# Gathering tokens by matmul for the first expert only, one-ahead token loads for every later expert, and slot clearing moved into the dense layer

A Trainium2 kernel in raw Bass, reviewed for correctness before it was run.

## The reference

~~~python
import jax, jax.numpy as jnp
from jax import lax
import numpy as np
D_MODEL = 1024
BATCH = 1
SEQ = 256
DEPTH = 2
MIX_WIDTH = D_MODEL
A_HEADS = 8
A_HEAD_DIM = 64
IDX_HEADS = 8
IDX_DIM = 64
TOPK_MAX = 256
Q_BLOCK = 128
B_HEADS = 4
B_KEY_DIM = 64
B_VAL_DIM = 128
GATE_RANK = 16
GATE_TAU = 16.0
CHUNK = 64
D_FF = 2816
N_EXPERTS = 8
TOP_K_EXPERTS = 2
MOE_BLOCK = 256
N_DENSE = (DEPTH + 1) // 2
N_MOE = DEPTH // 2
DN_ALPHA = (2 * DEPTH) ** 0.25
DN_BETA = (8 * DEPTH) ** -0.25
NORM_EPS = 1e-5
A_Q_W = A_HEADS * A_HEAD_DIM
A_K_W = A_HEAD_DIM
A_V_W = A_HEAD_DIM
I_Q_W = IDX_HEADS * IDX_DIM
I_K_W = IDX_DIM
I_W_W = IDX_HEADS
B_Q_W = B_HEADS * B_KEY_DIM
B_K_W = B_HEADS * B_KEY_DIM
B_V_W = B_HEADS * B_VAL_DIM
B_G_W = B_HEADS * B_VAL_DIM
B_A_W = GATE_RANK
SEG_WIDTHS = (A_Q_W, A_K_W, A_V_W, I_Q_W, I_K_W, I_W_W, B_Q_W, B_K_W, B_V_W, B_G_W, B_A_W)
VALUE_SEGS = (2, 8)
PROJ_WIDTH = A_Q_W + A_K_W + A_V_W + I_Q_W + I_K_W + I_W_W + B_Q_W + B_K_W + B_V_W + B_G_W + B_A_W
kernel_name = 'hybrid_dsa_gla_deepnorm_moe'
def _split_points():
    pts, acc = [], 0
    for w in SEG_WIDTHS[:-1]:
        acc += w
        pts.append(acc)
    return pts
def layer_norm(x, g, b):
    xf = x.astype(jnp.float32)
    mu = jnp.mean(xf, axis=-1, keepdims=True)
    var = jnp.mean(jnp.square(xf - mu), axis=-1, keepdims=True)
    y = (xf - mu) * lax.rsqrt(var + NORM_EPS) * g.astype(jnp.float32) + b.astype(jnp.float32)
    return y.astype(x.dtype)
def rms_norm(x, g):
    xf = x.astype(jnp.float32)
    y = xf * lax.rsqrt(jnp.mean(jnp.square(xf), axis=-1, keepdims=True) + NORM_EPS)
    return (y * g.astype(jnp.float32)).astype(x.dtype)
def alibi_slopes(n):
    return jnp.exp2(-8.0 * jnp.arange(1, n + 1, dtype=jnp.float32) / n)
def dsa_attention(q, k, v, q_idx, k_idx, w_idx):
    bsz, L = q.shape[0], q.shape[1]
    k_top = min(TOPK_MAX, L // 4)
    n_blocks = L // Q_BLOCK
    slopes = alibi_slopes(A_HEADS)
    key_pos = jnp.arange(L)
    scale = A_HEAD_DIM ** -0.5
    idx_scale = IDX_DIM ** -0.5
    k_idx_f = k_idx.astype(jnp.float32)
    gather = jax.vmap(lambda table, ids: table[ids])
    def block(i):
        t0 = i * Q_BLOCK
        qb = lax.dynamic_slice_in_dim(q, t0, Q_BLOCK, axis=1)
        qib = lax.dynamic_slice_in_dim(q_idx, t0, Q_BLOCK, axis=1)
        wib = lax.dynamic_slice_in_dim(w_idx, t0, Q_BLOCK, axis=1)
        qpos = t0 + jnp.arange(Q_BLOCK)
        s_idx = jnp.einsum('bthd,bsd->bths', qib.astype(jnp.float32), k_idx_f) * idx_scale
        scores = jnp.einsum('bth,bths->bts', wib.astype(jnp.float32), jax.nn.relu(s_idx))
        causal = key_pos[None, :] <= qpos[:, None]
        scores = jnp.where(causal[None], scores, -jnp.inf)
        _, sel = lax.top_k(scores, k_top)
        k_sel = gather(k, sel)
        v_sel = gather(v, sel)
        dist = (qpos[None, :, None] - sel).astype(jnp.float32)
        logits = jnp.einsum('bthd,btkd->bthk', qb, k_sel).astype(jnp.float32) * scale
        logits = logits - slopes[None, None, :, None] * dist[:, :, None, :]
        logits = jnp.where((dist >= 0)[:, :, None, :], logits, -jnp.inf)
        p = jax.nn.softmax(logits, axis=-1)
        return jnp.einsum('bthk,btkd->bthd', p.astype(v.dtype), v_sel)
    outs = lax.map(block, jnp.arange(n_blocks))
    return outs.transpose(1, 0, 2, 3, 4).reshape(bsz, L, A_HEADS * A_HEAD_DIM)
def gla(q, k, v, log_a):
    bsz, L = q.shape[0], q.shape[1]
    nc = L // CHUNK
    def to_chunks(z):
        return z.astype(jnp.float32).reshape(bsz, nc, CHUNK, B_HEADS, -1).transpose(1, 0, 3, 2, 4)
    qc = to_chunks(q) * (B_KEY_DIM ** -0.5)
    kc, vc, gc = to_chunks(k), to_chunks(v), to_chunks(log_a)
    tri = jnp.tril(jnp.ones((CHUNK, CHUNK), dtype=bool))
    def step(state, inp):
        qi, ki, vi, gi = inp
        b = jnp.cumsum(gi, axis=2)
        b_last = b[:, :, -1:, :]
        inter = jnp.einsum('bhtd,bhde->bhte', qi * jnp.exp(b), state)
        diff = b[:, :, :, None, :] - b[:, :, None, :, :]
        decay = jnp.exp(jnp.where(tri[None, None, :, :, None], diff, -jnp.inf))
        attn = jnp.einsum('bhtd,bhsd,bhtsd->bhts', qi, ki, decay)
        out = inter + jnp.einsum('bhts,bhse->bhte', attn, vi)
        new_state = jnp.exp(b_last)[:, :, 0, :, None] * state + \
            jnp.einsum('bhsd,bhse->bhde', ki * jnp.exp(b_last - b), vi)
        return new_state, out
    init = jnp.zeros((bsz, B_HEADS, B_KEY_DIM, B_VAL_DIM), jnp.float32)
    _, outs = lax.scan(step, init, (qc, kc, vc, gc))
    return outs.transpose(1, 0, 3, 2, 4).reshape(bsz, L, B_HEADS, B_VAL_DIM).astype(q.dtype)
def hybrid_mixer(h, w_in, w_a2, b_a, gla_g, w_out):
    bsz, L, _ = h.shape
    proj = h @ w_in
    aq, ak, av, iq, ik, iw, bq, bk, bv, bg, ba = jnp.split(proj, _split_points(), axis=-1)
    y_a = dsa_attention(
        aq.reshape(bsz, L, A_HEADS, A_HEAD_DIM), ak, av,
        iq.reshape(bsz, L, IDX_HEADS, IDX_DIM), ik, iw * (IDX_HEADS ** -0.5))
    log_a = jax.nn.log_sigmoid((ba @ w_a2 + b_a).astype(jnp.float32)) / GATE_TAU
    o = gla(bq.reshape(bsz, L, B_HEADS, B_KEY_DIM), bk.reshape(bsz, L, B_HEADS, B_KEY_DIM),
            bv.reshape(bsz, L, B_HEADS, B_VAL_DIM), log_a.reshape(bsz, L, B_HEADS, B_KEY_DIM))
    o = rms_norm(o, gla_g) * jax.nn.silu(bg.reshape(bsz, L, B_HEADS, B_VAL_DIM))
    y = jnp.concatenate([y_a, o.reshape(bsz, L, B_HEADS * B_VAL_DIM)], axis=-1)
    return y @ w_out
def swiglu(h, w_gate, w_up, w_down):
    return (jax.nn.silu(h @ w_gate) * (h @ w_up)) @ w_down
def moe_swiglu(h, w_router, b_router, we_gate, we_up, we_down):
    bsz, L, d = h.shape
    n_tok = bsz * L
    xf = h.reshape(n_tok, d)
    logits = (xf @ w_router + b_router).astype(jnp.float32)
    top_val, top_idx = lax.top_k(logits, TOP_K_EXPERTS)
    gates = jax.nn.softmax(top_val, axis=-1)
    n_assign = n_tok * TOP_K_EXPERTS
    e_flat = top_idx.reshape(-1)
    tok_flat = jnp.repeat(jnp.arange(n_tok, dtype=jnp.int32), TOP_K_EXPERTS)
    g_flat = gates.reshape(-1)
    order = jnp.argsort(e_flat)
    e_sorted = e_flat[order]
    counts = jnp.bincount(e_flat, length=N_EXPERTS)
    padded = ((counts + MOE_BLOCK - 1) // MOE_BLOCK) * MOE_BLOCK
    start = jnp.cumsum(counts) - counts
    pstart = jnp.cumsum(padded) - padded
    pend = pstart + padded
    dest = pstart[e_sorted] + (jnp.arange(n_assign) - start[e_sorted])
    n_blocks = -(-n_assign // MOE_BLOCK) + N_EXPERTS
    n_rows = n_blocks * MOE_BLOCK
    buf_tok = jnp.zeros((n_rows,), jnp.int32).at[dest].set(tok_flat[order])
    buf_gate = jnp.zeros((n_rows,), jnp.float32).at[dest].set(g_flat[order])
    blk_expert = jnp.minimum(
        jnp.searchsorted(pend, jnp.arange(n_blocks) * MOE_BLOCK, side='right'), N_EXPERTS - 1)
    def run_block(args):
        toks, gts, e = args
        y = swiglu(xf[toks], we_gate[e], we_up[e], we_down[e])
        return y * gts[:, None].astype(y.dtype)
    yb = lax.map(run_block, (buf_tok.reshape(n_blocks, MOE_BLOCK),
                             buf_gate.reshape(n_blocks, MOE_BLOCK), blk_expert))
    out = jax.ops.segment_sum(yb.reshape(n_rows, d), buf_tok, num_segments=n_tok)
    return out.reshape(bsz, L, d)
def setup_inputs(seed: int = 0) -> dict:
    key = jax.random.key(seed)
    ks = jax.random.split(key, 20)
    f32 = jnp.float32
    nrm = lambda k, shape: jax.random.normal(k, shape, f32)
    col_scale = jnp.concatenate([
        jnp.full((w,), DN_BETA if i in VALUE_SEGS else 1.0, f32) for i, w in enumerate(SEG_WIDTHS)])
    return {
        'x': nrm(ks[0], (BATCH, SEQ, D_MODEL)),
        'c': nrm(ks[1], (BATCH, D_MODEL)),
        'w_in': nrm(ks[2], (DEPTH, D_MODEL, PROJ_WIDTH)) * (D_MODEL ** -0.5) * col_scale,
        'w_a2': nrm(ks[3], (DEPTH, GATE_RANK, B_HEADS * B_KEY_DIM)) * (GATE_RANK ** -0.5),
        'b_a': 0.1 * nrm(ks[4], (DEPTH, B_HEADS * B_KEY_DIM)),
        'gla_norm_g': 1.0 + 0.1 * nrm(ks[5], (DEPTH, B_VAL_DIM)),
        'w_out': nrm(ks[6], (DEPTH, MIX_WIDTH, D_MODEL)) * (MIX_WIDTH ** -0.5) * DN_BETA,
        'w_mod': nrm(ks[7], (DEPTH, D_MODEL, 6 * D_MODEL)) * (D_MODEL ** -0.5) * 0.1,
        'b_mod': 0.01 * nrm(ks[8], (DEPTH, 6 * D_MODEL)),
        'ln_g': 1.0 + 0.1 * nrm(ks[9], (DEPTH, 2, D_MODEL)),
        'ln_b': 0.02 * nrm(ks[10], (DEPTH, 2, D_MODEL)),
        'ffn_w_gate': nrm(ks[11], (N_DENSE, D_MODEL, D_FF)) * (D_MODEL ** -0.5),
        'ffn_w_up': nrm(ks[12], (N_DENSE, D_MODEL, D_FF)) * (D_MODEL ** -0.5),
        'ffn_w_down': nrm(ks[13], (N_DENSE, D_FF, D_MODEL)) * (D_FF ** -0.5) * DN_BETA,
        'w_router': nrm(ks[14], (N_MOE, D_MODEL, N_EXPERTS)) * (D_MODEL ** -0.5),
        'b_router': 0.01 * nrm(ks[15], (N_MOE, N_EXPERTS)),
        'moe_w_gate': nrm(ks[16], (N_MOE, N_EXPERTS, D_MODEL, D_FF)) * (D_MODEL ** -0.5),
        'moe_w_up': nrm(ks[17], (N_MOE, N_EXPERTS, D_MODEL, D_FF)) * (D_MODEL ** -0.5),
        'moe_w_down': nrm(ks[18], (N_MOE, N_EXPERTS, D_FF, D_MODEL)) * (D_FF ** -0.5) * DN_BETA,
    }
def reference(x, c, w_in, w_a2, b_a, gla_norm_g, w_out, w_mod, b_mod, ln_g, ln_b,
              ffn_w_gate, ffn_w_up, ffn_w_down, w_router, b_router,
              moe_w_gate, moe_w_up, moe_w_down):
    c_act = jax.nn.silu(c)
    for l in range(DEPTH):
        mod = (c_act @ w_mod[l] + b_mod[l])[:, None, :]
        sh1, sc1, g1, sh2, sc2, g2 = jnp.split(mod, 6, axis=-1)
        h = x * (1.0 + sc1) + sh1
        y = hybrid_mixer(h, w_in[l], w_a2[l], b_a[l], gla_norm_g[l], w_out[l])
        x = layer_norm(DN_ALPHA * x + (1.0 + g1) * y, ln_g[l, 0], ln_b[l, 0])
        h = x * (1.0 + sc2) + sh2
        if l % 2 == 0:
            j = l // 2
            y = swiglu(h, ffn_w_gate[j], ffn_w_up[j], ffn_w_down[j])
        else:
            j = l // 2
            y = moe_swiglu(h, w_router[j], b_router[j], moe_w_gate[j], moe_w_up[j], moe_w_down[j])
        x = layer_norm(DN_ALPHA * x + (1.0 + g2) * y, ln_g[l, 1], ln_b[l, 1])
    return x
_drawn_inputs = setup_inputs
def setup_inputs(seed=0):
    import zlib
    import numpy as np
    out = dict(_drawn_inputs(seed))
    spreads = {}
    factors = {'b_a': 4.067, 'b_mod': 2.701, 'b_router': 21.744}
    for name, (base, spread) in spreads.items():
        noise = np.random.default_rng([zlib.crc32(name.encode()), seed]).standard_normal(out[name].shape)
        drawn = base * np.exp(spread * noise) if base else spread * noise
        out[name] = __import__('jax').numpy.asarray(drawn.astype(out[name].dtype))
    for name, factor in factors.items():
        out[name] = (out[name] * factor).astype(out[name].dtype)
    return out
~~~

## The kernel before

This version passed the check below.

Parts that the change does not touch are left out, as marked.

~~~python
from contextlib import ExitStack
import concourse.bass as bass
from concourse import mybir
F32 = mybir.dt.float32
F32R = mybir.dt.float32r
I32 = mybir.dt.int32
ALU = mybir.AluOpType
ACT = mybir.ActivationFunctionType
AX = mybir.AxisListType
P = 128
D = 1024
KT = D // P
T = 256
TT = T // P
DEPTH = 2
A_HEADS = 8
TOPK = min(256, T // 4)
B_HEADS = 4
B_DV = 128
RANK = 16
D_FF = 2816
FC = 256
STEPS = D_FF // FC
NE = 8
CHUNK_AT = (0, 1024, 2048)
CHUNK_W = (1024, 1024, 768)
TILES = (8, 8, 6)
HALF = [w // 4 for w in CHUNK_W]
WMAX = 1024
NRAW = 14
GROUPS = 3
SLOTS = GROUPS * 32
PASSES = -(-T // SLOTS)
GU_AT, DOWN_AT = (None, 0, 12, 24), (8, 20, 32)
PER_EXPERT, FIRST = 35, 8
PER_PAIR = 2 * PER_EXPERT
ROWS = (PASSES * NE + 1) * SLOTS
FREE = 8
LAST1, LAST2 = NE // 2 - 1, PASSES * NE // 2 - 1
UNITC = 256
ALPHA = (2 * DEPTH) ** 0.25
EPS = 1e-5
NEG = -1.0e30
FILL = -1.0e38
TAKEN = -3.0e38
SQ = 64 ** -0.5
BLK = 32
NBLK = P // BLK
AQ, AK, AV, IQ, IK, IW, BQ, BK, BV, BG, BA = 0, 512, 576, 640, 1152, 1216, 1224, 1480, 1736, 2248, 2760
U_BQ, U_BA, U_BK, U_IQ0, U_IQ1, U_KEYS, U_AQ0, U_AQ1, U_BV0, U_BV1, U_BG0, U_BG1 = range(12)
W_IN_UNITS = [(BQ, 256), (BA - RANK, 2 * RANK), (BK, 256), (IQ, 256), (IQ + 256, 256), (IK, 72), (AQ, 256), (AQ + 256, 256),
              (BV, 256), (BV + 256, 256), (BG, 256), (BG + 256, 256)]
NIN = len(W_IN_UNITS)
W_OUT_ORDER = (0, 2, 1, 3)
NU = NIN + len(W_OUT_ORDER)
PLAIN = 2
NSPLIT = NU - PLAIN
KW = 200
MODS = [(0, 2), (0, 3), (0, 4), (1, 0), (1, 1), (1, 3), (1, 4), (0, 5), (1, 2), (1, 5)]
FIRST_MOD = 2
GATES = {2: 0, 9: 1, 10: 2, 11: 3}
MOD_ROWS = [(m + FIRST_MOD, l, a, k) for m, (l, a) in enumerate(MODS) for k in range(KT)]
ROWS_DENSE, ROWS_MIX1 = 24, 64
ROWS_AT_STEP = (0, 5, 5, 5, 5, 4, 4, 4, 4, 4, 0)
MOD_AT_STEP = {3: 5, 5: 6, 6: 7, 8: 8}
FIRST_ROWS = [(1, k) for k in range(4)] + [(a, k + 4 * a) for k in range(4) for a in (1, 0)] + [(0, k) for k in range(4, 8)]
X_AFTER = (9, 11)
HF0, HF1, YC0, YC1, X0 = range(5)
NROWBUF = X0 + 8
HF, YC = [HF0, HF1], [YC0, YC1]
ROW_BUF = (YC + YC + YC + HF + [YC0, X0 + 4, X0 + 2, X0 + 3] + HF + [X0 + i for i in range(8)] + HF
           + (HF + YC) * 10
           + YC + HF + [YC0, X0 + 6, X0 + 4, X0 + 5] + HF + [X0 + i for i in range(4)] + HF)
PT_BANK = (6, 7, 0, 1, 3, 0)
TOKEN_BANK = {1: ((1, 2), (4, 5)), 2: ((0, 1), (2, 3)), 3: ((1, 2), (0, 3))}
KT_ORDER = (4, 5, 6, 7, 0, 1, 2, 3)
YT_BANK, YT_PAIR = (6, 7, 0, 3), (2, 3, 0, 1)
HEAD_GROUPS = [(0, range(p, 8, 2), 128) for p in range(2)] + [(1, range(g + p, g + p + 4, 2), 256) for g in (0, 4) for p in range(2)]
NG = len(HEAD_GROUPS)
def hybrid_decoder(nc, x, c, w_in, w_a2, b_a, gla_norm_g, w_out, w_mod, b_mod, ln_g, ln_b,
# ... lines 81 to 83 left out
    with ctx:
# ... lines 85 to 94 left out
        def sem(name):
            return ctx.enter_context(nc.semaphore(name))
# ... lines 97 to 215 left out
        slots = nc.dram_tensor("slots", [ROWS, D], F32, kind="Internal").ap()
# ... lines 217 to 225 left out
            for l in range(DEPTH)]
        u_at = [over - 48 * 1024, over - 40 * 1024, over - 8 * 1024, hidT_at]
        uh_at = [over - 32 * 1024, over - 24 * 1024, over - 16 * 1024]
        u_raw = [place(f"u_raw{i}", [P, KT, UNITC], at=at) for i, at in enumerate(u_at)]
        u_low = [place(f"u_low{i}", [P, KT, UNITC], F32R, at=at) for i, at in enumerate(u_at)]
        u_high = [place(f"u_high{i}", [P, KT, UNITC], F32R, at=at) for i, at in enumerate(uh_at)]
        raw_at = [over + 8192 * i for i in (0, 1, 2, 3, 6, 7, 8, 9, -6, -5, -4, -3, -2, -1)]
        assert over + 80 * 1024 <= end
        raw_w = [place(f"raw_w{i}", [P, 2, WMAX], at=raw_at[i]) for i in range(NRAW)]
        one_P = place("one_P", [P, TT, 2, SLOTS], at=over + 40 * 1024)
        heT = [place(f"heT{i}", [P, GROUPS, 8, 32], at=hidT_at + 3072 * i) for i in range(2)]
        he = place("he", [P, GROUPS, 256], at=hidT_at + 8192)
        xg = place("xg", [P, 2, GROUPS, KT, 32], at=hTH_at)
        y_sum = place("y_sum", [P, D], at=hTL_at)
        x_rows = place("x_rows", [P, GROUPS, 256], at=hTL_at + 4096)
        last_G = place("last_G", [P, TT, GROUPS, P], at=rows_at)
        gate3_half = place("gate3_half", [P, 512], at=hfull_at + 6144)
        back = [[place(f"back{t}_{j}", [P, D], at=over + (32 + 8 * t + 4 * j) * 1024) for j in range(2)] for t in range(TT)]
        last_S = place("last_S", [P, GROUPS, T], at=hTH_at)
# ... lines 245 to 247 left out
        XB, XB_ORDER = ((4, 5), (6, 3)), ((0, 0), (1, 0), (1, 1), (0, 1))
        gate3_row = mod_acc[0]
        bank = [ctx.enter_context(nc.psum_tensor(f"bank{i}", [P, 512], F32)) for i in range(8)]
# ... lines 251 to 273 left out
        def gate_up_in(q):
# ... lines 275 to 277 left out
            return raw_g[b][:], raw_u[b][:]
        def mm3(out_ap, aH, aL, bH, bL, first, last):
            nc.tensor.matmul(out_ap, aH, bH, start=first, stop=False)
            nc.tensor.matmul(out_ap, aH, bL, start=False, stop=False)
# ... lines 282 to 291 left out
        def unit_landed(l, u):
            return 16 * sum(len(unit_parts(i, v)) for i in range(l + 1) for v in range(NU)
                            if v % 4 == u % 4 and (i < l or v <= u))
        def landed(first, g, ends):
            total = 0
            for i in range(first, g + 1, NRAW):
# ... lines 298 to 301 left out
            return total
        def slot_landed(pr, n, ends):
            g = FIRST + n
            return pr * landed(g, g + PER_PAIR - NRAW, False) + landed(g % NRAW, g, ends)
        @block.sync
        def _(sp):
            for i, (a, k) in enumerate(FIRST_ROWS):
                sp.dma_start(mod_first[:, k, a * D:(a + 1) * D], w_mod[0, k * P:(k + 1) * P, a * D:(a + 1) * D]).then_inc(mod_ld[i], 16)
                if i == 0:
                    sp.dma_start(c_col[:], c.rearrange("a (j p) -> p (a j)", p=P), allow_slow_non_contiguous=True).then_inc(s["c_ld"], 16)
                if i in X_AFTER:
                    t = X_AFTER.index(i)
                    sp.dma_start(x_sb[:, t, :], x[0, t * P:(t + 1) * P, :]).then_inc(s["x_ld"], 16)
            def load_mod_rows(*rows):
                for n in rows:
                    m, l, a, k = MOD_ROWS[n]
# ... lines 318 to 333 left out
                    if n == ROWS_DENSE:
                        sp.wait_ge(s["hT_L"], 4)
                        sp.wait_ge(s["f_gu"], 2)
                        sp.wait_ge(s["x_ln"], 2)
                    if n == ROWS_MIX1:
# ... lines 339 to 341 left out
            def unit_load(l, u):
                if u >= 4:
                    sp.wait_ge(s["proj"], l * NU + u - 3)
                elif l:
                    if u < 2:
                        sp.wait_ge(s["f_guL"], 2 * (STEPS - 2))
                    elif u == 2:
                        sp.wait_ge(s["f_gu"], 2 * (STEPS - 1))
                    else:
                        sp.wait_ge(s["f_d"], 4 * STEPS)
                for src, at in unit_parts(l, u):
                    sp.dma_start(u_raw[u % 4][:, :, at:at + src.shape[-1]], src.rearrange("(k p) f -> p k f", p=P))\
# ... lines 354 to 400 left out
            def load_down(e, pr, n, c):
                for a in (1, 0, *range(2, TILES[c] // 2)):
# ... lines 403 to 406 left out
                    sp.dma_start(raw_w[i][:].rearrange("p j d -> p (j d)"),
                                 md[e, first:first + 256, :].rearrange("(p j) d -> p (j d)", j=2)).then_inc(m_ld[i], 16)
            def expert_loads(e, pr, par, following):
                n = par * PER_EXPERT
                for cc in (1, 2, 3):
# ... lines 412 to 438 left out
        def _(pool):
# ... lines 440 to 447 left out
            pool.dma_start(wr[:], w_router[0].rearrange("(k p) e -> p k e", p=P)).then_inc(s["small_ld"], 16)
            pool.dma_start(br_row[:], b_router[0:1, :].broadcast_to([P, NE])).then_inc(s["small_ld"], 16)
            link(pool.memset(ident[:], 0.0))
            link(pool.affine_select(out=ident[:], in_=ident[:], compare_op=ALU.not_equal, fill=1.0, base=0,
# ... lines 452 to 477 left out
            def norm_power(ph):
                for t in range(TT):
                    pool.wait_ge(s["mv"], ph * TT + t + 1)
                    link(pool.tensor_scalar(veps[:, t:t + 1], mv[:, t, 1:2], EPS, None, ALU.add))
                    rows = pool.tensor_tensor(rstd[:, t:t + 1], veps[:, t:t + 1], half_neg[:, 0:1], ALU.pow)
                    if ph < 3:
                        link(rows)
                        rows = pool.tensor_scalar(shift_n[:, t:t + 1], mv[:, t, 0:1], rstd[:, t:t + 1], -1.0, ALU.mult, ALU.mult)
                    rows.then_inc(s["rstd"], 1)
            def gate_bias(l, a, row):
                pool.dma_start(row[:], b_mod[l:l + 1, a * D:(a + 1) * D].broadcast_to([P, D])).then_inc(s["brow_ld"], 16)
            def clear_slots(first, end):
                for E in range(first, end):
                    if E:
                        pool.wait_ge(s["zeroed"], 16 * E)
                    rows = slice((E + 1) * SLOTS, (E + 2) * SLOTS)
                    pool.dma_start(slots[rows, :].rearrange("r (a c) -> r a c", a=4),
                                   zeros[0:SLOTS, :].unsqueeze(1).broadcast_to([SLOTS, 4, 256])).then_inc(s["zeroed"], 16)
            def mixer(l):
                link(pool.memset(wa2[:], 0.0))
                for q in range(4):
                    pool.dma_start(wa2[BLK * q + RANK:BLK * (q + 1), :], w_a2[l]).then_inc(s["wa2_ld"], 16)
                pool.memset(qfP[:], 0.0)
                pool.memset(qxP[:], 0.0).then_inc(s["pads"], 1)
                if l:
                    pool.wait_ge(s["x_ln"], 4)
                load_rows(2 * l)
                pool.dma_start(gnorm[:], gla_norm_g[l:l + 1, :].broadcast_to([P, B_DV])).then_inc(s["gn_ld"], 16)
                pool.wait_ge(s["lg_ps"], NG * l + 2)
                if l:
                    clear_slots(16, PASSES * NE)
                else:
                    clear_slots(0, 8)
                for t in range(TT):
                    pool.wait_ge(s["ssq"], l * TT + t + 1)
                    link(pool.tensor_scalar(rms[:, t, :], ssq[:, t, :], 1.0 / B_DV, EPS, ALU.mult, ALU.add))
                    pool.tensor_tensor(rms[:, t, :], rms[:, t, :], half_neg[:, 4:8], ALU.pow).then_inc(s["rms"], 1)
            pool.wait_ge(s["mod_sum"], 2)
            gate_bias(0, 2, g_row)
            mixer(0)
            norm_power(0)
            gate_bias(0, 5, g_row)
            pool.wait_ge(s["x_ln"], 2)
            load_rows(1)
            pool.wait_ge(s["f_gu"], 2 * STEPS - 2)
            clear_slots(8, 16)
            norm_power(1)
            gate_bias(1, 2, g_row)
            mixer(1)
            pool.wait_ge(s["mod_ps"], 10)
            gate_bias(1, 5, gate3_row)
            norm_power(2)
            pool.wait_ge(s["zeroed"], 16 * PASSES * NE)
            pool.wait_ge(s["xsplit"], 4)
            pool.wait_ge(s["row_to"], 1)
# ... lines 533 to 547 left out
        def _(act):
            A = nc.scalar.activation
# ... lines 550 to 556 left out
            def conv_unit(l, u):
# ... lines 558 to 560 left out
                elif l:
                    act.wait_ge(s["f_gu"], 2 * (STEPS - 1))
                dst, src = u_high[(u - PLAIN) % 3], u_raw[u % 4]
                if u == U_KEYS:
                    A(dst[:, :, 0:P], src[:, :, 0:P], ACT.Copy).then_inc(s["wH"], 1)
                else:
                    A(dst[:], src[:], ACT.Copy).then_inc(s["wH"], 1)
            def evacuate(l, u):
                b = bank[4 + u % 2]
# ... lines 570 to 577 left out
                elif u == U_KEYS:
                    A(ikP[0:64, 0, :], b[64:128, 0:T], ACT.Copy)
                    A(ikP[64:128, 1, :], b[64:128, 0:T], ACT.Copy)
                    own = b[:, T:T + 144].rearrange("p (t h) -> p t h", t=2)
                    A(iw[:], own[:, :, 0:8], ACT.Copy, scale=8 ** -0.5).then_inc(s["ik"], 1)
                    A(akP[0:64, 0, :], b[0:64, 0:T], ACT.Copy)
                    A(akP[64:128, 1, :], b[0:64, 0:T], ACT.Copy)
# ... lines 585 to 598 left out
            def high_of_tokens(ph):
                for h in ((1, 0) if ph else (0, 1)):
                    if ph and h:
                        act.wait_ge(s["hfull_a"], ph * KT)
                    else:
                        act.wait_ge(s["hfull"], ph * KT + (KT if ph else 4 * h + 4))
                    A(hT_H[:, 4 * h:4 * h + 4, :], hfull[:, 4 * h:4 * h + 4, :], ACT.Copy).then_inc(s["hT_H"], 1)
            def normalise(ph):
                for t in range(TT):
# ... lines 608 to 640 left out
            def prob_copy(l, g):
                act.wait_ge(s["pt_ps"], l * NG + g + 1)
                dst = pT0[:, 4 * g:4 * g + 4, :] if g < 2 else pT1[:, 4 * (g - 2):4 * (g - 2) + 4, :]
                A(dst, bank[PT_BANK[g]][:].rearrange("p (a b) -> p a b", a=4), ACT.Copy).then_inc(s["pt_sb"], 1)
            def mixer(l):
                conv_unit(l, U_BK)
# ... lines 647 to 663 left out
                for k in range(NG):
                    act.wait_ge(s["idx_ps"], l * NG + k + 1)
                    if k >= 2:
                        act.wait_ge(s["idxacc"], l * NG + k - 1)
                    A(relu[k % 2][:], bank[k % 4][:], ACT.Relu).then_inc(s["relu"], 1)
                act.wait_ge(s["at_ps"], 3 * l + 3)
                A(at_sb[:, 2, :], bank[2][:], ACT.Copy).then_inc(s["at_sb"], 1)
                conv_unit(l, U_BV0)
                evacuate(l, U_AQ0)
# ... lines 673 to 696 left out
                for i, b in enumerate(YT_BANK):
                    act.wait_ge(s["yT_ps"], 4 * l + i + 1)
                    k = 2 * YT_PAIR[i]
                    A(hT_H[:, k:k + 2, :], bank[b][:].rearrange("p (a t) -> p a t", a=2), ACT.Copy).then_inc(s["yT_H"], 1)
                    if i == 1:
                        conv_unit(l, NIN + 2)
                conv_unit(l, NIN + 3)
            mixer(0)
            def dense_conv_gu(q):
# ... lines 706 to 708 left out
                else:
                    act.wait_ge(s["f_gu"], 2 * (q - 1))
                for i, k in enumerate("gu"):
                    act.wait_ge(f_ld[k][2 if q == 2 else b], 16 if q == 2 else 16 * (q // 2 + q % 2))
                    A(gu_H[b][:, :, i * FC:(i + 1) * FC], gate_up_in(q)[i], ACT.Copy).then_inc(s["f_guH"], 1)
            normalise(0)
            high_of_tokens(1)
            def dense_conv_d(q, dst):
                act.wait_ge(f_ld["d"][q % 2], 16 * (q // 2 + 1))
                for j in range(2):
                    if 1 <= q < STEPS - 1:
                        act.wait_ge(s["f_d"], 4 * q)
                    A(dst[:, j, :], raw_d[q % 2][:, j, :], ACT.Copy).then_inc(s["f_dH"], 1)
            def hidden_high(t, b, dst):
                A(dst[:, t], bank[b][:, 0:256].rearrange("p (a t) -> p a t", a=2), ACT.Copy).then_inc(s["f_tH"], 1)
            for q in range(STEPS):
                if q + 1 < STEPS:
                    dense_conv_gu(q + 1)
                act.wait_ge(s["f_gu"], 2 * q + 1)
                if q >= 1:
                    act.wait_ge(s["f_hid"], 2 * q - 1)
# ... lines 730 to 736 left out
                if q == STEPS - 1:
                    dense_conv_d(q, d10_H)
                act.wait_ge(s["f_gu"], 2 * q + 2)
                if q >= 1:
                    act.wait_ge(s["f_hid"], 2 * q)
# ... lines 742 to 746 left out
                else:
                    if q >= 1:
                        act.wait_ge(s["f_d"], 4 * (q - 1) + 2)
                    hidden_high(0, 4, hidT_H)
            act.wait_ge(s["f_t"], 2 * STEPS)
            hidden_high(1, 7, hidT10_H)
            mixer(1)
            def silu_chunk(pr, par, cc):
                E, w = pr * 2 + par, HALF[cc % 3]
                act.wait_ge(s["m_used"], pr * PER_PAIR + (FIRST + par * PER_EXPERT + GU_AT[cc] + KT if cc else KT) + FREE)
                if not isinstance(E, int) or E or cc:
                    act.wait_ge(s["m_tH"], E * 9 + 3 * cc)
                for g in range(GROUPS):
                    A(he[:, g, 0:w].rearrange("s (j b c) -> s j b c", b=2, c=32),
                      bank[g][:, 0:w].rearrange("s (j c b) -> s j b c", b=2, c=32), ACT.Silu).then_inc(s["m_silu"], 1)
            def gathered(r, b):
                act.wait_ge(s["xg_ps"], r + 1)
                A(xg[:, :, :, 2 * r:2 * r + 2, :].rearrange("p i g k n -> p k (i g) n"),
                  bank[b][:, 0:4 * SLOTS].rearrange("p (k a n) -> p k a n", k=2, n=32), ACT.Copy).then_inc(s["xg"], 1)
            def expert_rows(E, pr, n):
                act.wait_ge(s["m_used"], pr * PER_PAIR + FIRST + n + FREE)
                act.wait_ge(s["y_kept"], E * 16 + 16)
                for g in range(GROUPS):
                    for h in range(2):
                        last = A(y_sum[32 * g:32 * g + 32, h * 512:h * 512 + 512], bank[3 + g][64 * h:64 * h + 32, :], ACT.Copy)
                    last.then_inc(s["m_y0"], 1)
                act.wait_ge(s["m_y1"], E + 1)
                act.dma_start(slots[bass.ds(E * SLOTS, SLOTS), :], y_sum[0:SLOTS, :]).then_inc(s["y_kept"], 16)
            def load_tokens(E):
                act.wait_ge(s["x_turned"], E + 1)
                rows = slots[bass.ds(E * SLOTS + 3 * SLOTS, SLOTS), :].rearrange("(g s) (q c) -> q s g c", g=GROUPS, q=4)
                for q in range(4):
                    act.dma_start(x_rows[32 * q:32 * q + 32, :, :], rows[q]).then_inc(s["x_rows"], 16)
            act.wait_ge(s["proj"], 2 * NU)
            normalise(2)
            for i, (t, h) in enumerate(XB_ORDER):
                act.wait_ge(s["xb_ps"], i + 1)
                A(xb[t][:, h * 512:(h + 1) * 512], bank[XB[t][h]][:], ACT.Copy).then_inc(s["xsplit"], 1)
            act.wait_ge(s["lg8"], 1)
            A(v2[:, 3, :], v2[:, 2, :], ACT.Exp).then_inc(s["expd"], 1)
            for r in range(4):
                gathered(r, 6 if r % 2 == 0 else 4)
            silu_chunk(0, 0, 0)
            act.wait_ge(s["sent"], 16 * 2 * TT)
            def act_expert(pr, par, final, ends):
                E = pr * 2 + par
                expert_rows(E, pr, par * PER_EXPERT)
                if not final:
                    load_tokens(E)
                silu_chunk(pr, par, 1)
                if ends:
                    act.wait_ge(s["y_kept"], E * 16 + 32)
                    A(tick[:, 3:4], tick[:, 0:1], ACT.Copy).then_inc(s["y_all"], 1)
                silu_chunk(pr, par, 2)
                if not ends:
                    silu_chunk(pr, par, 3)
            act.wait_ge(s["npass"], 1)
            n_last = act.value_load(npass_i[0:1, 1:2], min_val=LAST1, max_val=LAST2)
            with act.Fori(0, n_last) as pr:
                act_expert(pr, 0, False, False)
                act_expert(pr, 1, False, False)
            act_expert(n_last, 0, True, False)
            act.wait_ge(s["modT"], 11)
            act_expert(n_last, 1, True, True)
            for h in range(2):
                p = slice(64 * h, 64 * h + 64)
                A(gate3_half[p, :], gate3_row[p, h * 512:(h + 1) * 512], ACT.Copy).then_inc(s["g3"], 1)
            act.wait_ge(s["m_st"], 1)
            A(last_S[:, 0:2, :], bank[6][:].rearrange("p (g t) -> p g t", g=2), ACT.Copy)
            A(last_S[:, 2, :], bank[7][:, 0:T], ACT.Copy).then_inc(s["m_S"], 1)
        @block.tensor
        def _(pe):
            mm = nc.tensor.matmul
# ... lines 820 to 865 left out
            def project(l, u, between=None):
# ... lines 867 to 893 left out
                WH, WL, W = u_high[(u - PLAIN) % 3], u_low[u % 4], u_raw[u % 4]
# ... lines 895 to 918 left out
            def project_out(l, i, kts, tiles=range(TT)):
                u, v = NIN + i, W_OUT_ORDER[i]
                pe.wait_ge(s["wL"], l * NSPLIT + u - PLAIN + 1)
                WH, WL = u_high[(u - PLAIN) % 3], u_low[u % 4]
# ... lines 923 to 929 left out
            def head_products(l, lhsT, rhs, groups, free, signal):
                for k in groups:
                    t, heads, keys = HEAD_GROUPS[k]
                    if k >= 4:
                        pe.wait_ge(s[free], l * NG + k - 2)
                    for i, h in enumerate(heads):
                        for p in range(2):
# ... lines 937 to 954 left out
            def mixer(l):
# ... lines 956 to 1022 left out
                for h in range(A_HEADS):
                    if h == A_HEADS - 2:
                        pe.wait_ge(s["pt_sb"], l * NG + NG)
                    e = slice(h * 64, (h + 1) * 64)
                    mm4(bank[1][:, e], pT1[:, 2 * h, :], av[:, 0, :], start=True, stop=False)
# ... lines 1028 to 1054 left out
            def hidden_transposes(t, b):
                for j in range(2):
                    last = nc.tensor.transpose(b[:, j * P:(j + 1) * P], hid[:, t, j * P:(j + 1) * P], ident[:])
                return last
            def down(t, j, y, first, last_of_all):
                hH, hL, dH, dL = (hidT10_H, hidT10_L, d10_H, d10_L) if last_of_all is not None else (hidT_H, hidT_L, d_H, d_L)
                for h in range(2):
# ... lines 1062 to 1078 left out
            for q in range(STEPS):
                p = q - 1
                if q == 0:
                    gate_up_plain(0).then_inc(s["f_gu"], 1)
                else:
                    if q == 1:
                        pe.wait_ge(s["hT_L"], 4)
                    pe.wait_ge(s["f_guL"], 2 * q)
                    pe.wait_ge(s["f_hid"], 2 * p + 1)
                    gate_up(bank[0], lambda k: hT_H[:, k, 0:P], lambda k: hT_L[:, k, 0:P], (q + 1) % 2).then_inc(s["f_gu"], 1)
                if q >= 1:
                    pe.wait_ge(s["f_hid"], 2 * p + 2)
# ... lines 1091 to 1093 left out
                if q == 0:
                    gate_up_plain(1).then_inc(s["f_gu"], 1)
                else:
                    gate_up(bank[1], lambda k: hT_H[:, k, P:T], lambda k: hT_L[:, k, P:T], (q + 1) % 2).then_inc(s["f_gu"], 1)
                if 1 <= q < STEPS - 1:
                    for t in range(2):
# ... lines 1100 to 1115 left out
            for t in range(2):
                pe.wait_ge(s["f_tL"], 2 * p + 1 + t)
                for j in range(2):
                    pe.wait_ge(s["f_dL"], 2 * p + j + 1)
                    down(t, j, ybank[t], False, None).then_inc(s["f_d"], 1)
                if t == 0:
                    pe.wait_ge(s["f_hid"], 2 * q + 2)
# ... lines 1123 to 1127 left out
                for j in range(2):
                    pe.wait_ge(s["f_dL"], 2 * q + j + 1)
                    down(t, j, ybank[t], False, j == 1).then_inc(s["f_d"], 1)
            mixer(1)
            transposed_tile(3, 0)
# ... lines 1133 to 1153 left out
            sel = rt[8]
            mm4(bank[7][:, 16:24], upper[:], sel[:, 0, :], start=True, stop=True)
            mm4(bank[7][:, 24:32], ones[:, 0:P], sel[:, 0, :], start=True, stop=False)
            mm4(bank[7][:, 24:32], upper[:], sel[:, 1, :], start=False, stop=True)
            mm4(bank[7][:, 32:40], ones[:, 0:P], sel[:, 0, :], start=True, stop=False)
            mm4(bank[7][:, 32:40], ones[:, 0:P], sel[:, 1, :], start=False, stop=True).then_inc(s["rank_ps"], 1)
            def gather(r, b):
                for i in range(2):
                    for t in range(TT):
                        last = mm(bank[b][:, i * 2 * SLOTS:(i + 1) * 2 * SLOTS], xb[t][:].rearrange("p (f b) -> p b f", b=KT)[:, 2 * r + i, :],
                                  one_P[:, t].rearrange("p i n -> p (i n)"), start=(t == 0), stop=(t == TT - 1))
                last.then_inc(s["xg_ps"], 1)
            def gate_up_tile(pr, n, k, c, i, ends=False):
                W = raw_w[(FIRST + n) % NRAW]
                pe.wait_ge(m_ld[(FIRST + n) % NRAW], slot_landed(pr, n, ends))
                cols = W[:, :, 0:CHUNK_W[c]].rearrange("k m (j r) -> k m j r", r=256)
                for g in range(GROUPS):
                    for q in range(4):
                        last = mm(bank[g][32 * q:32 * q + 32, 0:2 * HALF[c]].rearrange("s (m j r) -> s m j r", m=2, r=64),
                                  xg[:, i, g, k, :], cols[:, :, :, 64 * q:64 * q + 64], start=(k == 0), stop=(k == KT - 1))
                last.then_inc(s["m_used"], 1)
            def down_pairs(E, pr, par, n, c, ends):
# ... lines 1176 to 1178 left out
                for a in range(TILES[c] // 2):
                    W = raw_w[(FIRST + n + a) % NRAW]
                    pe.wait_ge(m_ld[(FIRST + n + a) % NRAW], slot_landed(pr, n + a, ends))
                    for g in range(GROUPS):
                        for q in range(4):
# ... lines 1184 to 1189 left out
            for r in range(4):
                if r >= 2:
                    pe.wait_ge(s["xg"], r - 1)
                gather(r, 6 if r % 2 == 0 else 4)
            for k in range(KT):
                if k % 2 == 0:
                    pe.wait_ge(s["xg"], k // 2 + 1)
                gate_up_tile(0, k - FIRST, k, 0, 0)
            pe.wait_ge(s["npass"], 1)
            n_last = pe.value_load(npass_i[0:1, 1:2], min_val=LAST1, max_val=LAST2)
            def pe_expert(pr, par, final, ends):
                E = pr * 2 + par
                for cc in (1, 2, 3):
                    if cc < 3 or not ends:
                        if cc == 3:
                            pe.wait_ge(s["xg"], E + 4)
                        pe.wait_ge(s["m_hid"], E * 9 + 3 * cc)
                        for k in range(KT):
                            gate_up_tile(pr, par * PER_EXPERT + GU_AT[cc] + k, k, cc % 3, par if cc < 3 else 1 - par, ends)
                    if cc == 3 and ends:
                        pe.wait_ge(s["m_oS"], 1)
                        for g in range(GROUPS):
                            for t in range(TT):
                                last = nc.tensor.transpose(bank[6 + g // 2][:, g % 2 * T + t * P:g % 2 * T + (t + 1) * P], last_G[:, t, g, :], ident[:])
                        last.then_inc(s["m_st"], 1)
# ... lines 1215 to 1233 left out
        def _(dve):
            V = nc.vector
# ... lines 1236 to 1296 left out
            def low_of_tokens(ph):
                for i, h in enumerate((1, 0) if ph else (0, 1)):
                    k = slice(4 * h, 4 * h + 4)
                    dve.wait_ge(s["hT_H"], 2 * ph + i + 1)
                    V.tensor_tensor(hT_L[:, k, :], hfull[:, k, :], hT_H[:, k, :].bitcast(F32), ALU.subtract)\
                        .then_inc(s["hT_L"], 1)
            def condition_rows(rows):
                for n in rows:
                    m, l, a, k = MOD_ROWS[n]
# ... lines 1306 to 1530 left out
            for q in range(STEPS):
# ... lines 1532 to 1556 left out
                else:
                    hidden_low(0, 4, hidT10_L, hidT10_H)
            dve.wait_ge(s["f_tH"], 2 * STEPS)
            hidden_low(1, 7, hidT10_L, hidT10_H)
            gate_apply(9, (0, 1), g_row)
            def dense_terms(t):
                dve.wait_ge(s["f_d"], 4 * STEPS - (4 if t == 0 else 0))
                for h in range(2):
                    cc = slice(h * 512, (h + 1) * 512)
# ... lines 1566 to 1593 left out
            dve.wait_ge(s["rank_ps"], 1)
            link(V.tensor_scalar(rank[:], bank[7][:, 16:32].rearrange("p (t e) -> p t e", t=2), 1.0, None, ALU.add))
            link(V.tensor_tensor(rank_m[:], rank[:], sel[:], ALU.mult))
            link(V.memset(rank_tab[:], -1.0))
            V.tensor_scalar(rank_tab[:, :, 1:1 + NE], rank_m[:], -1.0, None, ALU.add)
            for p in range(1, PASSES):
                last = V.tensor_scalar(rank_tab[:, :, 1 + p * NE:1 + (p + 1) * NE], rank_m[:], -1.0 - p * SLOTS, None, ALU.add)
            link(last)
            link(V.tensor_reduce(npass_f[:, 0:1], bank[7][:, 32:40], AX.X, ALU.max))
            def pair_one_hot(col):
                for t in range(TT):
                    for i in range(2):
                        last = V.tensor_scalar(one_P[:, t, i, :], slot_id[:, 0:SLOTS], rank_tab[:, t, bass.ds(col + i, 1)], None, ALU.is_equal)
                last.then_inc(s["G"], 1)
            pair_one_hot(1)
            link(V.tensor_scalar(npass_f[:, 1:2], npass_f[:, 0:1], float(SLOTS), 1.0, ALU.is_gt, ALU.add))
            for p in range(2, PASSES):
                link(V.tensor_scalar(npass_f[:, 2:3], npass_f[:, 0:1], float(p * SLOTS), None, ALU.is_gt))
                link(V.tensor_tensor(npass_f[:, 1:2], npass_f[:, 1:2], npass_f[:, 2:3], ALU.add))
            link(V.tensor_scalar(npass_f[:, 2:3], npass_f[:, 1:2], NE / 2.0, -1.0, ALU.mult, ALU.add))
            V.tensor_copy(npass_i[:], npass_f[:, 1:3]).then_inc(s["npass"], 1)
            dve.wait_ge(s["expd"], 1)
            link(V.tensor_scalar(v2[:, 4, :], v2[:, 3, :], 1.0, None, ALU.add))
            link(V.reciprocal(v2[:, 0, :], v2[:, 4, :]))
# ... lines 1618 to 1646 left out
            norm_out(2)
            def hidden_chunk(pr, par, cc):
                E, w = pr * 2 + par, HALF[cc % 3]
                def blocks(g):
                    dve.wait_ge(s["m_hid"], E * 9 + 3 * cc + (g + 1))
                    V.transpose(heT[(par + cc) % 2][:, g, 0:w // 32, :].rearrange("s n c -> s (n c)"), he[:, g, 0:w]).then_inc(s["m_tH"], 1)
                for g in range(GROUPS):
                    dve.wait_ge(s["m_silu"], E * 9 + 3 * cc + g + 1)
# ... lines 1655 to 1659 left out
            def expert_rows(E):
                for g in range(GROUPS):
                    dve.wait_ge(s["m_y0"], E * GROUPS + (g + 1))
                    for h in range(2):
                        a = y_sum[32 * g:32 * g + 32, h * 512:h * 512 + 512]
                        last = V.tensor_tensor(a, a, bank[3 + g][64 * h + 32:64 * h + 64, :], ALU.add)
                last.then_inc(s["m_y1"], 1)
            def turn_tokens(E, par):
                dve.wait_ge(s["x_rows"], E * 64 + 64)
                for g in range(GROUPS):
                    last = V.transpose(xg[:, par, g].rearrange("p k n -> p (k n)"), x_rows[:, g, :].rearrange("p (f b) -> p b f", b=KT))
                last.then_inc(s["x_turned"], 1)
                dve.wait_ge(s["x_turned"], E + 2)
                V.memset(tick[:, 4:5], 0.0).then_inc(s["xg"], 1)
            def accumulate(E, quarters, banks):
                for i, b in zip(quarters, banks):
                    t, h = i // 2, i % 2
                    a = ycat[:, t, h * 512:(h + 1) * 512]
                    dve.wait_ge(s["m_sc"], i + 1)
                    V.scalar_tensor_tensor(out=a, in0=bank[b][:], scalar=gate_tab[:, t, bass.ds(E, 1)],
                                           in1=a, op0=ALU.mult, op1=ALU.add).then_inc(s["m_acc"], 1)
            hidden_chunk(0, 0, 0)
            def dve_expert(pr, par, final, ends):
                E = pr * 2 + par
                expert_rows(E)
                hidden_chunk(pr, par, 1)
                hidden_chunk(pr, par, 2)
                if not final:
                    turn_tokens(E, par)
                if not ends:
                    hidden_chunk(pr, par, 3)
            dve.wait_ge(s["npass"], 1)
            n_last = dve.value_load(npass_i[0:1, 1:2], min_val=LAST1, max_val=LAST2)
            with dve.Fori(0, n_last) as pr:
                dve_expert(pr, 0, False, False)
                dve_expert(pr, 1, False, False)
            n_done = n_last * 2 + 2
            V.memset(tick[:, 6:7], 0.0).then_inc(s["m_end"], 1)
            dve_expert(n_last, 0, True, False)
            dve_expert(n_last, 1, True, True)
            for t in range(TT):
                last = V.tensor_scalar(last_G[:, t].rearrange("p g (q s) -> p g q s", q=4),
                                       slot_id[:, 0:SLOTS].rearrange("p (g s) -> p g s", g=GROUPS).unsqueeze(2).broadcast_to([P, GROUPS, 4, 32]),
                                       rank_tab[:, t, bass.ds(n_done, 1)], None, ALU.is_equal)
            last.then_inc(s["m_oS"], 1)
            dve.wait_ge(s["came"], 32 * TT)
            for t in range(TT):
                link(V.tensor_scalar(ycat[:, t, :], back[t][0][:], gate_back[:, 0, t:t + 1], None, ALU.mult))
                link(V.scalar_tensor_tensor(out=ycat[:, t, :], in0=back[t][1][:], scalar=gate_back[:, 1, t:t + 1], in1=ycat[:, t, :],
# ... lines 1709 to 1712 left out
            dve.wait_ge(s["g3"], 2)
            dve.wait_ge(s["m_used"], n_last * PER_PAIR + FIRST + PER_PAIR - KT + FREE)
            for g in range(GROUPS):
                V.tensor_tensor(y_last[:, g, :], bank[3 + g][:], gate3_half[:], ALU.mult).then_inc(s["m_y1"], 1)
# ... lines 1717 to 1733 left out
_INS = ["x", "c", "w_in", "w_a2", "b_a", "gla_norm_g", "w_out", "w_mod", "b_mod", "ln_g", "ln_b",
        "ffn_w_gate", "ffn_w_up", "ffn_w_down", "w_router", "b_router", "moe_w_gate", "moe_w_up", "moe_w_down"]
_OUTS = [((1, T, D), "float32")]
def kernel(**inputs):
# ... lines 1738 to 1742 left out
    for name in _INS:
        a = np.ascontiguousarray(inputs[name])
        arrays[f"in_{name}_dram"] = a
        args.append(nc.dram_tensor(f"in_{name}_dram", a.shape, mybir.dt.from_np(a.dtype), kind="ExternalInput").ap())
    for i, (shape, dtype) in enumerate(_OUTS):
        args.append(nc.dram_tensor(f"out_{i}_dram", shape, mybir.dt.from_np(np.dtype(dtype)), kind="ExternalOutput").ap())
# ... lines 1749 to 1752 left out
~~~

## The change

The one-hot matmul that builds the token operand before the expert loop now serves expert 0 alone, which halves `one_P`, the gather matmuls and their evacuation. Every later expert takes its rows from `slots`, loaded and turned during the expert just before it instead of two before. All 24 slot blocks are now cleared during the dense feed-forward, paced by `f_gu` through `CLEAR_AT`, so the two mixers no longer carry this traffic.

~~~diff
--- before.py
+++ after.py
@@ -34,8 +34,9 @@
 GU_AT, DOWN_AT = (None, 0, 12, 24), (8, 20, 32)
 PER_EXPERT, FIRST = 35, 8
 PER_PAIR = 2 * PER_EXPERT
 ROWS = (PASSES * NE + 1) * SLOTS
+CLEAR_AT = (*range(5, 17), 17, 17, 18, 18, 19, 19, 20, 20, 21, 21, 22, 22)
 FREE = 8
 LAST1, LAST2 = NE // 2 - 1, PASSES * NE // 2 - 1
 UNITC = 256
 ALPHA = (2 * DEPTH) ** 0.25
@@ -231,9 +232,9 @@
         u_high = [place(f"u_high{i}", [P, KT, UNITC], F32R, at=at) for i, at in enumerate(uh_at)]
         raw_at = [over + 8192 * i for i in (0, 1, 2, 3, 6, 7, 8, 9, -6, -5, -4, -3, -2, -1)]
         assert over + 80 * 1024 <= end
         raw_w = [place(f"raw_w{i}", [P, 2, WMAX], at=raw_at[i]) for i in range(NRAW)]
-        one_P = place("one_P", [P, TT, 2, SLOTS], at=over + 40 * 1024)
+        one_P = place("one_P", [P, TT, SLOTS], at=over + 40 * 1024)
         heT = [place(f"heT{i}", [P, GROUPS, 8, 32], at=hidT_at + 3072 * i) for i in range(2)]
         he = place("he", [P, GROUPS, 256], at=hidT_at + 8192)
         xg = place("xg", [P, 2, GROUPS, KT, 32], at=hTH_at)
         y_sum = place("y_sum", [P, D], at=hTL_at)
@@ -485,12 +486,11 @@
                         rows = pool.tensor_scalar(shift_n[:, t:t + 1], mv[:, t, 0:1], rstd[:, t:t + 1], -1.0, ALU.mult, ALU.mult)
                     rows.then_inc(s["rstd"], 1)
             def gate_bias(l, a, row):
                 pool.dma_start(row[:], b_mod[l:l + 1, a * D:(a + 1) * D].broadcast_to([P, D])).then_inc(s["brow_ld"], 16)
-            def clear_slots(first, end):
-                for E in range(first, end):
-                    if E:
-                        pool.wait_ge(s["zeroed"], 16 * E)
+            def clear_slots():
+                for E in range(PASSES * NE):
+                    pool.wait_ge(s["f_gu"], CLEAR_AT[E])
                     rows = slice((E + 1) * SLOTS, (E + 2) * SLOTS)
                     pool.dma_start(slots[rows, :].rearrange("r (a c) -> r a c", a=4),
                                    zeros[0:SLOTS, :].unsqueeze(1).broadcast_to([SLOTS, 4, 256])).then_inc(s["zeroed"], 16)
             def mixer(l):
@@ -502,13 +502,8 @@
                 if l:
                     pool.wait_ge(s["x_ln"], 4)
                 load_rows(2 * l)
                 pool.dma_start(gnorm[:], gla_norm_g[l:l + 1, :].broadcast_to([P, B_DV])).then_inc(s["gn_ld"], 16)
-                pool.wait_ge(s["lg_ps"], NG * l + 2)
-                if l:
-                    clear_slots(16, PASSES * NE)
-                else:
-                    clear_slots(0, 8)
                 for t in range(TT):
                     pool.wait_ge(s["ssq"], l * TT + t + 1)
                     link(pool.tensor_scalar(rms[:, t, :], ssq[:, t, :], 1.0 / B_DV, EPS, ALU.mult, ALU.add))
                     pool.tensor_tensor(rms[:, t, :], rms[:, t, :], half_neg[:, 4:8], ALU.pow).then_inc(s["rms"], 1)
@@ -518,10 +513,9 @@
             norm_power(0)
             gate_bias(0, 5, g_row)
             pool.wait_ge(s["x_ln"], 2)
             load_rows(1)
-            pool.wait_ge(s["f_gu"], 2 * STEPS - 2)
-            clear_slots(8, 16)
+            clear_slots()
             norm_power(1)
             gate_bias(1, 2, g_row)
             mixer(1)
             pool.wait_ge(s["mod_ps"], 10)
@@ -760,10 +754,10 @@
                     A(he[:, g, 0:w].rearrange("s (j b c) -> s j b c", b=2, c=32),
                       bank[g][:, 0:w].rearrange("s (j c b) -> s j b c", b=2, c=32), ACT.Silu).then_inc(s["m_silu"], 1)
             def gathered(r, b):
                 act.wait_ge(s["xg_ps"], r + 1)
-                A(xg[:, :, :, 2 * r:2 * r + 2, :].rearrange("p i g k n -> p k (i g) n"),
-                  bank[b][:, 0:4 * SLOTS].rearrange("p (k a n) -> p k a n", k=2, n=32), ACT.Copy).then_inc(s["xg"], 1)
+                A(xg[:, 0, :, 2 * r:2 * r + 2, :].rearrange("p g k n -> p k g n"),
+                  bank[b][:, 0:2 * SLOTS].rearrange("p (k g n) -> p k g n", k=2, n=32), ACT.Copy).then_inc(s["xg"], 1)
             def expert_rows(E, pr, n):
                 act.wait_ge(s["m_used"], pr * PER_PAIR + FIRST + n + FREE)
                 act.wait_ge(s["y_kept"], E * 16 + 16)
                 for g in range(GROUPS):
@@ -773,9 +767,9 @@
                 act.wait_ge(s["m_y1"], E + 1)
                 act.dma_start(slots[bass.ds(E * SLOTS, SLOTS), :], y_sum[0:SLOTS, :]).then_inc(s["y_kept"], 16)
             def load_tokens(E):
                 act.wait_ge(s["x_turned"], E + 1)
-                rows = slots[bass.ds(E * SLOTS + 3 * SLOTS, SLOTS), :].rearrange("(g s) (q c) -> q s g c", g=GROUPS, q=4)
+                rows = slots[bass.ds(E * SLOTS + 2 * SLOTS, SLOTS), :].rearrange("(g s) (q c) -> q s g c", g=GROUPS, q=4)
                 for q in range(4):
                     act.dma_start(x_rows[32 * q:32 * q + 32, :, :], rows[q]).then_inc(s["x_rows"], 16)
             act.wait_ge(s["proj"], 2 * NU)
             normalise(2)
@@ -787,12 +781,12 @@
             for r in range(4):
                 gathered(r, 6 if r % 2 == 0 else 4)
             silu_chunk(0, 0, 0)
             act.wait_ge(s["sent"], 16 * 2 * TT)
-            def act_expert(pr, par, final, ends):
+            def act_expert(pr, par, ends):
                 E = pr * 2 + par
                 expert_rows(E, pr, par * PER_EXPERT)
-                if not final:
+                if not ends:
                     load_tokens(E)
                 silu_chunk(pr, par, 1)
                 if ends:
                     act.wait_ge(s["y_kept"], E * 16 + 32)
@@ -802,13 +796,13 @@
                     silu_chunk(pr, par, 3)
             act.wait_ge(s["npass"], 1)
             n_last = act.value_load(npass_i[0:1, 1:2], min_val=LAST1, max_val=LAST2)
             with act.Fori(0, n_last) as pr:
-                act_expert(pr, 0, False, False)
-                act_expert(pr, 1, False, False)
-            act_expert(n_last, 0, True, False)
+                act_expert(pr, 0, False)
+                act_expert(pr, 1, False)
+            act_expert(n_last, 0, False)
             act.wait_ge(s["modT"], 11)
-            act_expert(n_last, 1, True, True)
+            act_expert(n_last, 1, True)
             for h in range(2):
                 p = slice(64 * h, 64 * h + 64)
                 A(gate3_half[p, :], gate3_row[p, h * 512:(h + 1) * 512], ACT.Copy).then_inc(s["g3"], 1)
             act.wait_ge(s["m_st"], 1)
@@ -1159,10 +1153,10 @@
             mm4(bank[7][:, 32:40], ones[:, 0:P], sel[:, 1, :], start=False, stop=True).then_inc(s["rank_ps"], 1)
             def gather(r, b):
                 for i in range(2):
                     for t in range(TT):
-                        last = mm(bank[b][:, i * 2 * SLOTS:(i + 1) * 2 * SLOTS], xb[t][:].rearrange("p (f b) -> p b f", b=KT)[:, 2 * r + i, :],
-                                  one_P[:, t].rearrange("p i n -> p (i n)"), start=(t == 0), stop=(t == TT - 1))
+                        last = mm(bank[b][:, i * SLOTS:(i + 1) * SLOTS], xb[t][:].rearrange("p (f b) -> p b f", b=KT)[:, 2 * r + i, :],
+                                  one_P[:, t, :], start=(t == 0), stop=(t == TT - 1))
                 last.then_inc(s["xg_ps"], 1)
             def gate_up_tile(pr, n, k, c, i, ends=False):
                 W = raw_w[(FIRST + n) % NRAW]
                 pe.wait_ge(m_ld[(FIRST + n) % NRAW], slot_landed(pr, n, ends))
@@ -1201,9 +1195,9 @@
                 E = pr * 2 + par
                 for cc in (1, 2, 3):
                     if cc < 3 or not ends:
                         if cc == 3:
-                            pe.wait_ge(s["xg"], E + 4)
+                            pe.wait_ge(s["xg"], E + 5)
                         pe.wait_ge(s["m_hid"], E * 9 + 3 * cc)
                         for k in range(KT):
                             gate_up_tile(pr, par * PER_EXPERT + GU_AT[cc] + k, k, cc % 3, par if cc < 3 else 1 - par, ends)
                     if cc == 3 and ends:
@@ -1599,14 +1593,11 @@
             for p in range(1, PASSES):
                 last = V.tensor_scalar(rank_tab[:, :, 1 + p * NE:1 + (p + 1) * NE], rank_m[:], -1.0 - p * SLOTS, None, ALU.add)
             link(last)
             link(V.tensor_reduce(npass_f[:, 0:1], bank[7][:, 32:40], AX.X, ALU.max))
-            def pair_one_hot(col):
-                for t in range(TT):
-                    for i in range(2):
-                        last = V.tensor_scalar(one_P[:, t, i, :], slot_id[:, 0:SLOTS], rank_tab[:, t, bass.ds(col + i, 1)], None, ALU.is_equal)
-                last.then_inc(s["G"], 1)
-            pair_one_hot(1)
+            for t in range(TT):
+                last = V.tensor_scalar(one_P[:, t, :], slot_id[:, 0:SLOTS], rank_tab[:, t, 1:2], None, ALU.is_equal)
+            last.then_inc(s["G"], 1)
             link(V.tensor_scalar(npass_f[:, 1:2], npass_f[:, 0:1], float(SLOTS), 1.0, ALU.is_gt, ALU.add))
             for p in range(2, PASSES):
                 link(V.tensor_scalar(npass_f[:, 2:3], npass_f[:, 0:1], float(p * SLOTS), None, ALU.is_gt))
                 link(V.tensor_tensor(npass_f[:, 1:2], npass_f[:, 1:2], npass_f[:, 2:3], ALU.add))
@@ -1678,26 +1669,26 @@
                     dve.wait_ge(s["m_sc"], i + 1)
                     V.scalar_tensor_tensor(out=a, in0=bank[b][:], scalar=gate_tab[:, t, bass.ds(E, 1)],
                                            in1=a, op0=ALU.mult, op1=ALU.add).then_inc(s["m_acc"], 1)
             hidden_chunk(0, 0, 0)
-            def dve_expert(pr, par, final, ends):
+            def dve_expert(pr, par, ends):
                 E = pr * 2 + par
                 expert_rows(E)
                 hidden_chunk(pr, par, 1)
                 hidden_chunk(pr, par, 2)
-                if not final:
-                    turn_tokens(E, par)
+                if not ends:
+                    turn_tokens(E, 1 - par)
                 if not ends:
                     hidden_chunk(pr, par, 3)
             dve.wait_ge(s["npass"], 1)
             n_last = dve.value_load(npass_i[0:1, 1:2], min_val=LAST1, max_val=LAST2)
             with dve.Fori(0, n_last) as pr:
-                dve_expert(pr, 0, False, False)
-                dve_expert(pr, 1, False, False)
+                dve_expert(pr, 0, False)
+                dve_expert(pr, 1, False)
             n_done = n_last * 2 + 2
             V.memset(tick[:, 6:7], 0.0).then_inc(s["m_end"], 1)
-            dve_expert(n_last, 0, True, False)
-            dve_expert(n_last, 1, True, True)
+            dve_expert(n_last, 0, False)
+            dve_expert(n_last, 1, True)
             for t in range(TT):
                 last = V.tensor_scalar(last_G[:, t].rearrange("p g (q s) -> p g q s", q=4),
                                        slot_id[:, 0:SLOTS].rearrange("p (g s) -> p g s", g=GROUPS).unsqueeze(2).broadcast_to([P, GROUPS, 4, 32]),
                                        rank_tab[:, t, bass.ds(n_done, 1)], None, ALU.is_equal)
~~~

## The check

The check is the build for the chip, then a run in the instruction-level simulator with its race detector on. The run must end, and the outputs must be finite and agree with the reference within bounds. The ways it can end:

A. it passes
B. a data race: two accesses to the same memory (SBUF, PSUM or DRAM) that nothing orders, a PSUM bank conflict among them
C. a semaphore race: a wait that different increments can meet, or an increment or clear that is not ordered with a wait and can change what the wait sees
D. deadlock or hang: instructions wait on each other for ever, whether the build finds the cycle, the simulator stops, or the run times out
E. NaN or inf turns up in an output or on the way
F. wrong values: finite, but they differ from the reference by more than the check allows
G. a read of memory that was never written or still holds another tile's data, or an access out of bounds
H. the build refuses the kernel: no space, an operand or instruction that the hardware rules do not allow, or a check of the builder such as low-precision accumulation
I. the chip stops the program with an error

## The review, before the run

**Slot blocks.** `expert_rows(E)` evacuates expert E-1 into block E, so expert e owns block e+1 for both its tokens and its result. The new offset `E * SLOTS + 2 * SLOTS` is block E+2, which holds expert E+1's tokens. The largest loading E is 2·11 = 22, so the rows are 2304 to 2399 and `ROWS` is 25·96 = 2400. This is in bounds.

Block 2 is now read at E = 0. It is cleared, the pool waits for `zeroed` ≥ 384 before scattering, and ScalarE waits for `sent` ≥ 64 before the first expert. The scatter code is not shown. One row index per assignment would serve both the scatter and the read-back, so experts 0 and 1 should be included.

**Rewriting a block after its read.** Block E is read in `load_tokens(E-2)` and written in `expert_rows(E)`. Between them `load_tokens(E-1)` waits for `x_turned` ≥ E. That value comes from `turn_tokens(E-2)`, which waited for all 64·(E-1) of `x_rows`. The read and the write are ordered.

**`xg` halves.** Expert E multiplies from half `par`. The cc == 3 tiles use `1 - par`, and `turn_tokens(E, 1 - par)` fills that half.
- The previous readers of that half are the cc = 1 and 2 tiles of expert E-1. VectorE reaches the transposes only after `m_silu` for chunk 2 of expert E, which follows those matmuls in PE order.
- Half 1 is no longer filled by `gathered`. Its first read is cc == 3 of expert 0, after `turn_tokens(0, 1)`, so no unwritten data is read.

**`xg` count.** Four increments come from `gathered` and one from each `turn_tokens`. After `turn_tokens(E)` the count is E+5, which matches `pe.wait_ge(s["xg"], E + 5)`. The ScalarE and VectorE increments are ordered, because the fifth follows silu work that needs the first gate-up tiles.

**Progress.** `turn_tokens(E)` needs loads that ScalarE issues before `silu_chunk(pr, par, 1)`, and chunks 1 and 2. None of these needs cc == 3 of expert E. Beyond what stands before it on ScalarE, `load_tokens(E)` needs only `turn_tokens(E-1)`. There is no cycle.

**Last pair.** Its first expert now loads and turns, and its second (`ends`) does neither. ScalarE and VectorE use the same condition, so `x_rows` and `x_turned` stay in step. `last_S` takes 3072 bytes at `hTH_at`, which is half 0; the last turn writes half 1.

**Gather shapes.** Each bank receives 2·96 columns, and "p (k g n)" with k=2, n=32 gives g=3. `xg[:, 0, :, 2r:2r+2, :]` permuted to p k g n agrees. The groups i = 0 and 1 run one after the other, so a later start flag clears bits but no data, as the Trainium skill's PSUM page states. `expert_rows(0)` still reads all of banks 3 to 5; the `XB` evacuation reads 512 columns of each, so they were filled.

**Clearing.** `CLEAR_AT` has 12 + 12 = 24 entries, the largest being 22, and `f_gu` reaches 2·11 = 22. The clears sit after `load_rows(1)` and `gate_bias(0, 5, g_row)`, so the dense tail does not wait on the pool. Several clears can share `zeroed` in flight, but the only visible wait is for the total of 384. The blocks are disjoint. `zeros` already served clears in mixer 0, late in the dense layer and in mixer 1, so its contents must hold throughout.

**Removed waits.** The `lg_ps` wait stood before the clears and the `rms` work. `rms` still has its `ssq` wait, and `gate3_row` still has `mod_ps` ≥ 10.

**One-hot.** `rank_tab[:, t, 1:2]` is expert 0 of pass 0, still behind `link(last)`. The new `one_P` is smaller and stays within its old bytes.

**Numerics.** Expert 1 now takes the path experts 2 and up already used, with the same feature order f·8+b.

**Least trust.** The new load into `x_rows` in the last pair runs after `m_end`, whose waiter is not shown. If that waiter reuses `hTL_at + 4096`, there is a race. No visible placement does this: `last_G`, `last_S`, `gate3_half` and `back` lie elsewhere.

A 0.80, B 0.08, C 0.02, D 0.03, E 0.01, F 0.03, G 0.02, H 0.01, I 0.00

Forecast: A

## The result

The version passed the check. It also gave the right result on a Trainium2 chip.

## Which parts matter

Each of these was run through the same check:

- the change without its part at lines 489 to 523 (from `def clear_slots(first, end):`) of the kernel before: passed the check
- the change without its part at lines 791 to 1164 (from `def act_expert(pr, par, final, ends):`) of the kernel before: was refused by the build ("ValueError: Input dims and shape must have the same length. input_dims = [["p"], ["i"], ["n"]], input_shape = [128, 96] /   line 1740, in kernel: hybrid_decoder(nc, *args) /   line 811, in hybrid_decoder: @block.tensor")
- the change without its part at lines 1205 to 1608 (from `pe.wait_ge(s["xg"], E + 4)`) of the kernel before: was refused by the build ("IndexError: too many indices for AP: access pattern is 3-dimensional, but 4 were indexed /   line 1743, in kernel: hybrid_decoder(nc, *args) /   line 1227, in hybrid_decoder: @block.vector")

## Why

**Slot blocks.** `expert_rows(E)` stores the previous expert's result at `E * SLOTS`, so expert e owns block e+1. The new offset `E * SLOTS + 2 * SLOTS` is block E+2, the tokens of expert E+1. The last loading E is at most 22, so the rows end at 2399 and `ROWS` is 2400. Leaving `3 * SLOTS` would have loaded expert E+2's rows for expert E+1, and at E = 22 would have run past the tensor (not run).

**Rewriting a block.** Block E is read by `load_tokens(E-2)` and stored over by `expert_rows(E)`, one expert closer than before. Between them ScalarE runs `load_tokens(E-1)`, whose `act.wait_ge(s["x_turned"], E + 1)` asks there for E. `turn_tokens(E-2)` gives that value, after `dve.wait_ge(s["x_rows"], E * 64 + 64)` has seen all four loads. One expert of distance is therefore enough.

**Halves of `xg`.** The PE multiplies cc 1 and 2 from half `par` and cc 3 from `1 - par`. `turn_tokens(E, 1 - par)` fills the half that cc 3 reads next. That half's earlier readers, cc 1 and 2 of expert E-1, come before expert E's tiles in PE order, and VectorE turns only after chunk 2 of expert E. With `par` kept, half 1 would have held no token rows of expert 1 when expert 0's cc 3 read it (not run).

**The count on `xg`.** `gathered` gives four increments and `turn_tokens(0)` to `turn_tokens(E)` give E+1, so `pe.wait_ge(s["xg"], E + 5)` means this expert's turn is done. The old `E + 4` would have been met by the previous turn, or at E = 0 by the gather, and the PE could have read the half while it was being rewritten. The run without that part does not show this: it stopped in the build, because `pair_one_hot` still indexed a now three-dimensional `one_P` with four indices.

**Last pair.** Its first expert must now load and turn, and its second must not. ScalarE and VectorE both use `if not ends`, so `x_rows` and `x_turned` stay in step. A turn without its load would leave VectorE waiting on `x_rows` (not run).

**Gather.** `bank[b][:, 0:2 * SLOTS]` is 192 columns, which is 2 k, 3 groups and 32 rows, as the destination wants. The two groups of a bank run one after the other. By the Trainium skill's PSUM page a starting matmul clears written-bits and not data, so the first group's columns survive. The run without the part at 791 to 1164 was refused because `gather` still rearranged `one_P` with an `i` axis, so it shows only that the shape changes belong together.

**Clearing.** `CLEAR_AT` has 12 + 12 = 24 entries, one for each of `PASSES * NE` blocks. Its largest, 22, is the total `f_gu` reaches over 11 steps; a 23 would have stopped the pool before `norm_power(1)` (not run). Dropping the wait between clears is safe because the blocks are disjoint and the wait for `zeroed` is for the total, 384. The run with the old clearing and the rest of the change passed, so the new expert loop does not need the clears to be moved.

**Not settled.** The scatter into `slots`, the first increment of `x_turned` and the waiter on `m_end` are in lines left out; the pass and the right result on the chip speak for them, not a line. No run shows how many passes its inputs needed, so the E = 22 edge rests on arithmetic.

## On a chip

The version also gave the right result on a Trainium2 chip, so little is left open for that run. What stays open is other timings and other routings: the Trainium skill's page "DMA: Bandwidth & Descriptors" says nothing but a completion semaphore's full count orders a dependent DMA, so the closer store-after-load on `slots` rests on the `x_rows` and `x_turned` waits in the code.

## The review in hindsight

The forecast of A was right. The deciding steps were three counts: block E+2 as the next expert's tokens, "After `turn_tokens(E)` the count is E+5", and the chain from `load_tokens(E-1)` through `x_turned` back to the loads of `load_tokens(E-2)`. Together they close the tighter distance between load, turn and use.

There is one small real flaw. The review says the clears stand after `load_rows(1)` and `gate_bias(0, 5, g_row)`, "so the dense tail does not wait on the pool". `norm_power(1)` stands after `clear_slots()` and supplies `rstd`, so the normalisation that follows does wait for the pool to pass its last clear. It is harmless because the last threshold, 22, is within what the dense steps reach; the review had counted that too, but its no-wait conclusion holds for the rows those two calls load, not for `rstd`.

The place of least trust, `x_rows` in the last pair after `m_end`, was a fair doubt from the visible lines, and the run reported no race there.

## What to carry to other kernels

When a prefetch is moved one trip closer to its use, recount together the source offset, the buffer half, the consumer's wait value and the trips that skip the load; here each of them had to change. Then find the wait that still separates the last read of a block from its next write. When waits between DMAs on one semaphore are dropped, check that their destinations are disjoint and that the consumer waits for the full total, since a partial count does not tell which bytes have landed.
